# A change to a kernel

A Trainium2 kernel in raw Bass. Each change is traced through the code before it is run; then its result is given, and at the end why.

## The inputs

From the reference program:

~~~python
D_MODEL = 1024
BATCH = 1
SEQ = 512
DEPTH = 1
GLA_HEADS = 4
GLA_KEY_DIM = D_MODEL // 2
GLA_VALUE_DIM = D_MODEL
GLA_HEAD_K = GLA_KEY_DIM // GLA_HEADS
GLA_HEAD_V = GLA_VALUE_DIM // GLA_HEADS
GATE_RANK = 16
GATE_NORMALIZER = 16.0
CHUNK = 64
POOL_GROUPS = 4
POOL_WIDTH = D_MODEL // 2
POOL_GROUP_W = POOL_WIDTH // POOL_GROUPS
POOL_OUT_GROUP_W = D_MODEL // POOL_GROUPS
POOL_WINDOWS = (2, 4, 8, 16)
N_BRANCHES = 2
D_FF = -(-8 * D_MODEL // (3 * 256)) * 256
IN_WIDTH = 2 * GLA_KEY_DIM + 2 * GLA_VALUE_DIM + 2 * GATE_RANK + POOL_WIDTH + N_BRANCHES * D_MODEL
EPS = 1e-6
ATTN_HEADS = 8
ATTN_HEAD_DIM = 64
ATTN_WIDTH = ATTN_HEADS * ATTN_HEAD_DIM
DILATED_PATTERNS = ((128, 1), (512, 4), (2048, 16))
ATTN_BLOCK = 128
N_BUCKETS = 32
MAX_DISTANCE = 2048
NEG_INF = -1e30
HGRN_HEADS = 8
HGRN_KEY_DIM = 128
HGRN_VAL_DIM = 128
HGRN_FDIM = HGRN_HEADS * HGRN_KEY_DIM
HGRN_WIDTH = HGRN_HEADS * HGRN_VAL_DIM
HGRN_CHUNK = 64
_drawn_inputs = setup_inputs
def setup_inputs(seed=0):
    out = dict(first_inputs(seed))
    for name, value in second_inputs(seed + 1).items():
        if name != "x":
            out[name + "_2"] = value
    return out
def setup_inputs(seed=0):
    import zlib
    import numpy as np
    out = dict(_drawn_inputs(seed))
    spreads = {}
    factors = {'b_decay_fwd': 5.754,
     'b_decay_bwd': 5.541,
     'gla_norm': 3.584,
     'b_ada_2': 3.353,
     'norm_g_2': 2.896,
     'hgrn_onorm_g_2': 4.064,
     'hgrn_lb_2': 5.58}
    for name, (base, spread) in spreads.items():
        noise = np.random.default_rng([zlib.crc32(name.encode()), seed]).standard_normal(out[name].shape)
        drawn = base * np.exp(spread * noise) if base else spread * noise
        out[name] = __import__('jax').numpy.asarray(drawn.astype(out[name].dtype))
    for name, factor in factors.items():
        out[name] = (out[name] * factor).astype(out[name].dtype)
    return out
~~~

## The kernel

This version passes the check below. Parts that the changes do not touch are left out, as marked.

~~~python
import concourse.bass as bass
from concourse import mybir
from contextlib import ExitStack
import math
import numpy as np
P = 128
DM = 1024
# ... lines 8 to 13 stand in the diff
LR = 2 * RANK
POOL_WINDOWS = (2, 4, 8, 16)
NG = len(POOL_WINDOWS)
PAD = 8
D_FF = 2816
FT = D_FF // P
# ... lines 20 to 32 left out
C_Q, C_K, C_V, C_R = 0, 512, 1024, 2048
# ... lines 34 to 40 left out
R_NM, R_GN, R_PS, R_NF, R_BF, R_BB, R_NG2, R_ADA = 0, 8, 16, 24, 32, 36, 40, 48
R_LB0, R_LB1, R_NFIN, R_C, R_ON, R_FG = 72, 80, 88, 96, 104, 105
U_LR, U_HEAD, U_C, U_POOL, U_BR, U_OUT = 0, 1, 17, 23, 24, 28
# ... lines 44 to 59 left out
def shape_constants():
    f = np.float32
    ident = np.eye(P, dtype=f)
# ... lines 63 to 67 left out
    for lev in range(S_LEVELS):
        half = 1 << lev
# ... lines 70 to 75 left out
    for g, w in enumerate(POOL_WINDOWS):
        for c in range(PAD):
            for side, pos in ((0, c), (1, L - PAD + c)):
                lo, hi = max(pos - w // 2, 0), min(pos + w - w // 2, L)
# ... lines 80 to 94 left out
def build(nc, inp, out):
# ... lines 96 to 102 left out
    raw = at("raw", 0, [P, 2, 16 * P])
    whi = at("whi", 16, [P, 2, 16 * P], f32r)
    wlo = at("wlo", 32, [P, 2, 16 * P], f32r)
    hhi = at("hhi", 48, [P, KT, L], f32r)
    hlo = at("hlo", 64, [P, KT, L], f32r)
    xres = at("xres", 80, [P, KT, L])
    sig_ga = at("sig_ga", 80, [P, KT, L])
    S0 = 96
    ident = at("ident", S0, [P, P])
# ... lines 112 to 114 left out
    vcol = at("vcol", S0 + 1, [P, P])
# ... lines 116 to 124 left out
    xss, xrs = amax[:, 0, :], amax[:, 1, :]
# ... lines 126 to 136 left out
    xnat = at("xnat", A0 + 16, [P, TT, DM])
    grow = at("grow", A0 + 33, [KT, P])
    vrow = at("vrow", A0 + 32, [P, P])
# ... lines 140 to 143 left out
    nsq = at("nsq", A0, [P, 2, L])
# ... lines 145 to 149 left out
    wlr = at("wlr", A0 + 58, [P, KT, LR])
# ... lines 151 to 219 left out
    with ctx:
        acc = [ctx.enter_context(nc.psum_tensor(f"acc{b}", [P, L], f32)) for b in range(4)]
        M = [ctx.enter_context(nc.psum_tensor(f"mid{b}", [P, L], f32)) for b in range(4)]
# ... lines 223 to 225 left out
        s_acc_free = [sem(f"acc_free{b}") for b in range(4)]
        s_unit_in = [sem(f"unit_in{b}") for b in range(2)]
# ... lines 228 to 230 left out
        s_acc_full = sem("acc_full")
        s_x_tr = sem("x_tr")
        s_x_res = sem("x_res")
        s_x_n = sem("x_n")
        s_x_rms = sem("x_rms")
        s_x_sq = sem("x_sq")
# ... lines 237 to 325 left out
        s_n_hi = sem("n_hi")
        s_n_lo = sem("n_lo")
        s_norm_acc = sem("norm_acc")
        s_norm_hi = sem("norm_hi")
        s_norm_ht = sem("norm_ht")
        s_norm_lo = sem("norm_lo")
# ... lines 332 to 348 left out
        s_r_sig = sem("r_sig")
        s_rows_in = sem("rows_in")
        s_col_mm = sem("col_mm")
        s_cols = sem("cols")
# ... lines 353 to 355 left out
        s_unit_hi = sem("unit_hi")
        s_unit_lo = sem("unit_lo")
# ... lines 358 to 361 left out
        s_x_in = [sem(f"x_in{t}") for t in range(TT)]
# ... lines 363 to 369 left out
        s_y_act = sem("y_act")
        s_y_dve = sem("y_dve")
        s_gsq_sum = sem("gsq_sum")
        s_y_out = sem("y_out")
# ... lines 374 to 386 stand in the diff
            return M[d][:, n * DV:(n + 1) * DV] if n < 2 else M[2][:, d * DV:(d + 1) * DV]
        def cols(t, k):
            return t[:, ds(k, 1), :].rearrange("p a n -> p (a n)") if not isinstance(k, int) else t[:, k, :]
# ... lines 390 to 397 left out
        def split_hi(act, u, slot, n=16 * P, lin=None, head=False):
            act.wait_ge(s_unit_in[slot], (head_count if head else unit_count)(u, slot))
            if later(used_before(u, lin)):
                act.wait_ge(s_acc_full, used_before(u, lin))
            nc.scalar.activation(whi[:, slot, 0:n], raw[:, slot, 0:n], ACT.Copy).then_inc(s_unit_hi, 1)
        def split_lo(pool, u, slot, n=16 * P):
            pool.wait_ge(s_unit_hi, u + 1)
            nc.gpsimd.tensor_tensor(wlo[:, slot, 0:n], raw[:, slot, 0:n], whi[:, slot, 0:n].bitcast(f32),
                                    ALU.subtract).then_inc(s_unit_lo, 1)
        def unit_count(u, slot):
            if isinstance(u, int):
                return 32 * ((u + 1) // 2) if u < U_POOL else 32 * (u // 2)
            return (u - slot) * 16
# ... lines 411 to 417 stand in the diff
                h = whi[:, slot, k * ncol + j * P:k * ncol + (j + 1) * P]
                lo = wlo[:, slot, k * ncol + j * P:k * ncol + (j + 1) * P]
                nc.tensor.matmul(acc[bank][:, :], h, xh[:, k, :], start=(k == 0), stop=False)
                nc.tensor.matmul(acc[bank][:, :], h, xl[:, k, :], start=False, stop=False)
                last = nc.tensor.matmul(acc[bank][:, :], lo, xh[:, k, :], start=False, stop=(k == nk - 1))
            last.then_inc(s_acc_full, 1)
        def pe_part(bank, slot, j, k0, k1):
            for k in range(k0, k1):
                ws = slice(k * 2 * P + j * P, k * 2 * P + (j + 1) * P)
                nc.tensor.matmul(acc[bank][:, :], whi[:, slot, ws], hhi[:, k, :], start=(k == 0), stop=False)
                nc.tensor.matmul(acc[bank][:, :], whi[:, slot, ws], hlo[:, k, :], start=False, stop=False)
                last = nc.tensor.matmul(acc[bank][:, :], wlo[:, slot, ws], hhi[:, k, :], start=False,
                                        stop=(k == KT - 1))
            if k1 == KT:
                last.then_inc(s_acc_full, 1)
        def pe_values(bank, slot, pair, xh, xl):
            for t in (2 * pair, 2 * pair + 1):
                o = acc[bank][:, (t % 2) * DV:(t % 2 + 1) * DV]
                for k in range(KT):
                    h, lo = whi[:, slot, k * DV:(k + 1) * DV], wlo[:, slot, k * DV:(k + 1) * DV]
# ... lines 438 to 441 left out
            last.then_inc(s_acc_full, 1)
# ... lines 443 to 446 left out
        def TL(u0, c, per=0, i=0):
            t = first_tile(u0) + c
            if isinstance(i, int):
                t += per * i
                return t % 4, t + 1, t // 4
            return t % 4, t + 1 + i * per, t // 4 + i * (per // 4)
# ... lines 453 to 455 left out
        w_in, w_in2 = inp["w_in"][0], inp["w_in_2"][0]
# ... lines 457 to 464 left out
        def row_load(eng, name, r):
# ... lines 466 to 468 left out
            eng.dma_start(vrow[r:r + v.shape[0], :], v).then_inc(s_rows_in, 16)
        block = ctx.enter_context(nc.Block())
        @block.sync
        def _(sp):
            def load(u, slot, src, nk=KT, ncol=2 * P):
                raw_free(sp, u)
                sp.dma_start(rawk(slot, nk, ncol), src).then_inc(s_unit_in[slot], 32)
            def load_pair(u, slot, w, ca, cb):
                raw_free(sp, u)
                sp.dma_start(rawk(slot, KT, 2 * P, 0, P), kview(w, ca, P)).then_inc(s_unit_in[slot], 16)
                sp.dma_start(rawk(slot, KT, 2 * P, P, P), kview(w, cb, P)).then_inc(s_unit_in[slot], 16)
# ... lines 480 to 494 stand in the diff
            head_loads(0, 1)
            with sp.Fori(1, GLA_HEADS) as h:
                head_loads(h, h * 4 + 1)
            for j in range(2):
                load(U_C + j, j % 2, kview(w_in, C_U + j * 256, 256))
            for j in range(4):
                load(U_C + 2 + j, j % 2, kview(w_in, C_GB + j * 256, 256))
# ... lines 502 to 506 left out
            for t in range(TT):
                sp.dma_start(xnat[:, t, :], xn[t]).then_inc(s_x_in[t], 16)
# ... lines 509 to 523 left out
            def ffn_out_load(i, j):
                u, half = U_FOUT + j + i * 4, FT // 2
                raw_free(sp, u)
                src = w_fout[(j % 2) * half * P:(j % 2 + 1) * half * P, :]
                sp.dma_start(rawk(j % 2, half, P), kview(src, i * 256 + (j // 2) * P, P))\
                    .then_inc(s_unit_in[j % 2], 32)
# ... lines 530 to 549 left out
            sp.wait_ge(s_acc_full, first_tile(U_VAL) + 1)
# ... lines 551 to 565 left out
            for wide, row in ((alpha_row, alpha_dram), (gain_row, inp["final_g_2"])):
                sp.dma_start(wide[:, :], bass.AP(tensor=row.tensor, offset=0, ap=[[0, P], [1, DM]]))\
                    .then_inc(s_rows_in, 16)
# ... lines 569 to 571 left out
            for t in range(TT):
                for h, ready in ((0, s_y_act), (1, s_y_dve)):
                    sp.wait_ge(ready, t + 1)
# ... lines 575 to 578 left out
        def _(act):
            A = nc.scalar.activation
            LN_EXP = "natural_log_exp_and_others"
            act.dma_start(grow[:, :], inp["norm_mix"][0].rearrange("(r p) -> r p", p=P)).then_inc(s_first_in, 16)
            def norm_square(n, k):
                if added(n) + max(k - 1, 0) > 0:
                    act.wait_ge(s_norm_acc, added(n) + max(k - 1, 0))
                A(nsq[:, k % 2, :], xres[:, k, :], ACT.Square).then_inc(s_norm_sq, 1)
            def norm_rs(n):
# ... lines 588 to 592 left out
                A(nrs[:, :], nrs[:, :], ACT.Exp, scale=-0.5).then_inc(s_norm_rs, 1)
            def norm_hi(n):
                for k in range(KT):
                    act.wait_ge(s_norm_ht, nth(n - 1) + k + 1)
# ... lines 597 to 622 stand in the diff
            act.wait_ge(s_acc_full, full)
            A(lrT[:, :], acc[b][:, :], ACT.Copy).then_inc(s_acc_free[b], 1)
# ... lines 625 to 631 stand in the diff
            def head_evict_qk(h):
                for c, dst, sc in ((0, gq, DK ** -0.5), (1, gk, 1.0)):
                    b, full, _ = TL(U_HEAD, c, 8, h)
                    act.wait_ge(s_acc_full, full)
                    if later(h):
# ... lines 637 to 647 stand in the diff
                t = lt[:, i % 2, :]
                A(t, M[i % 4][:, :], ACT.Abs, bias=vcol[:, R_BF + i:R_BF + i + 1]).then_inc(s_la_abs, 1)
                act.wait_ge(s_la_abs, i + 1)
                A(t, t, ACT.Exp, scale=-1.0).then_inc(s_la_exp, 1)
# ... lines 652 to 657 left out
            A(small[:, 24:32], vcol[:, R_C:R_C + KT], ACT.Sigmoid).then_inc(s_csig, 1)
            def head_evict_ga(h):
                for c in range(2):
                    b, full, _ = TL(U_HEAD, 2 + c, 8, h)
                    act.wait_ge(s_acc_full, full)
                    A(cols(sig_ga, h * 2 + c), acc[b][:, :], ACT.Sigmoid).then_inc(s_acc_free[b], 1)
            def head_evict_v(h):
                for c in range(2):
                    b, full, _ = TL(U_HEAD, 4 + c, 8, h)
                    act.wait_ge(s_acc_full, full)
# ... lines 668 to 670 left out
            def head_evict_r(h):
                for c in range(2):
                    b, full, _ = TL(U_HEAD, 6 + c, 8, h)
                    act.wait_ge(s_acc_full, full)
                    if later(h):
                        act.wait_ge(s_gfin, h * 2 + 1)
                    A(gr[:, c, :], acc[b][:, :], ACT.Sigmoid).then_inc(s_r_sig, 1)
            def derive(h):
                for d in range(2):
# ... lines 680 to 685 left out
                    A(ex[:, 0, :], b, ACT.Exp, scale=1.0 / 16).then_inc(s_gex, 1)
                    A(ex[:, 1, :], b, ACT.Exp, scale=-1.0 / 16).then_inc(s_gex, 1)
                    A(gfac[:, d, 0, 1 - d::2], last[:, d::2], ACT.Exp, scale=1.0 / 16).then_inc(s_gdec, 1)
                    A(gfac[:, d, 1, d::2], last[:, 1 - d::2], ACT.Exp, scale=1.0 / 16).then_inc(s_gdec, 1)
                    act.wait_ge(s_gdf, h * 2 + d + 1)
                    A(ex[:, 2, :], ex[:, 2, :], ACT.Exp, scale=1.0 / 16).then_inc(s_gex, 1)
            def gla_kdT(g):
                for d in range(2):
                    act.wait_ge(s_kd_tr, g * 2 + d + 1)
                    A(kdT[:, d, :, :].rearrange("p t k -> p (t k)"), M[d][:, :], ACT.Copy).then_inc(s_kdT, 1)
            def gla_squares(g):
                for j in range(2):
                    act.wait_ge(s_go, g * 2 + j + 1)
                    A(ex[:, j, :], M[j][:, :], ACT.Square).then_inc(s_gsq, 1)
            def gla_sum_hi(g):
                act.wait_ge(s_gsq_sum, g * 2 + 1)
                A(exh[:, :], ex[:, 0, :], ACT.Copy).then_inc(s_gsq, 1)
            def gla_rs(g):
                nc.scalar.preload_act_table_set(LN_EXP)
                act.wait_ge(s_gsum, g + 1)
                A(ex[:, 2, :], M[2][:, :], ACT.Ln, bias=eps_col[:, :]).then_inc(s_ln, 1)
                act.wait_ge(s_ln, g + 1)
                A(ex[:, 2, :], ex[:, 2, :], ACT.Exp, scale=-0.5).then_inc(s_grs, 1)
# ... lines 709 to 717 stand in the diff
                g = h - 1
                head_split(h, 0)
                head_evict_qk(h)
                gla_kdT(g)
                head_split(h, 1)
                head_evict_ga(h)
                head_split(h, 2)
# ... lines 725 to 727 left out
                head_split(h, 3)
# ... lines 729 to 732 left out
            for j in range(2):
                split_hi(act, U_C + j + 1, (j + 1) % 2)
                for c in range(2):
                    b, full, _ = TL(U_C, 2 * j + c)
                    act.wait_ge(s_acc_full, full)
                    act.wait_ge(s_upad_zero, 1)
                    A(upad[:, 2 * j + c, PAD:PAD + L], acc[b][:, :], ACT.Copy).then_inc(s_acc_free[b], 1)
                if j == 0:
                    gla_kdT(g)
            for j in range(4):
                if j < 3:
                    split_hi(act, U_C + 3 + j, (3 + j) % 2)
                else:
                    act.wait_ge(s_pw_in, 16)
                    act.wait_ge(s_b_ready, 8)
                    A(pwhi[:, :], pwraw[:, :], ACT.Copy).then_inc(s_unit_hi, 1)
# ... lines 749 to 754 left out
                if j == 2:
                    for m in range(NG):
                        act.wait_ge(s_gfin, 2 * GLA_HEADS + 1)
                        act.wait_ge(s_pooled, m + 1)
                        A(phi[:, m, :], upad[:, m, PAD:PAD + L], ACT.Copy).then_inc(s_p_hi, 1)
                    for k in range(KT):
                        A(ohi[:, k, :], o_all[:, k, :], ACT.Copy).then_inc(s_o_hi, 1)
                for c in range(2):
                    b, full, _ = TL(U_C, 4 + 2 * j + c)
                    act.wait_ge(s_acc_full, full)
                    act.wait_ge(s_der, 6 * GLA_HEADS)
                    A(gbm[:, 2 * j + c, :], acc[b][:, :], ACT.Sigmoid).then_inc(s_acc_free[b], 1)
            for j in range(4):
                split_hi(act, U_BR + j + 1, (j + 1) % 2, lin=first_tile(U_POOL) if j == 0 else None)
                for c in range(2):
                    k = 2 * j + c
                    act.wait_ge(s_merged, k + 1)
                    A(mhi[:, k, :], sig_ga[:, k, :], ACT.Copy).then_inc(s_merge_hi, 1)
# ... lines 773 to 863 left out
            def att_exp(g):
                for m, q in enumerate(Q_ORDER):
                    n = (q + 1) * P
                    act.wait_ge(s_amax, g * TT + m + 1)
                    for a in range(2):
                        A(apr[:, a, q, 0:n], apr[:, a, q, 0:n], ACT.Exp, bias=amax[:, a, q:q + 1],
                          accum_out=aden[:, a, q:q + 1]).then_inc(s_aexp, 1)
# ... lines 871 to 1063 left out
            for t in range(TT):
# ... lines 1065 to 1073 left out
                A(ynat[:, t, 0:L], ynat[:, t, 0:L], ACT.Copy, scale=xrs[:, t:t + 1]).then_inc(s_y_act, 1)
        @block.vector
        def _(dve):
# ... lines 1077 to 1079 left out
            def dve_low(u, slot, n=16 * P):
                dve.wait_ge(s_unit_lo, u)
                dve.wait_ge(s_unit_hi, u + 1)
                V.tensor_tensor(wlo[:, slot, 0:n], raw[:, slot, 0:n], whi[:, slot, 0:n].bitcast(f32), ALU.subtract)\
                    .then_inc(s_unit_lo, 1)
# ... lines 1085 to 1097 left out
            def norm_add(n, k):
# ... lines 1099 to 1103 left out
                V.tensor_tensor(nacc[:, :], nacc[:, :], nsq[:, k % 2, :], ALU.add).then_inc(s_norm_acc, 1)
            def norm_split(n, g, rs=nrs, shift=False):
                def low(k):
                    dve.wait_ge(s_norm_hi, nth(n + 1) + k + 1)
                    h = hhi[:, k, :].bitcast(f32)
                    if shift:
                        V.scalar_tensor_tensor(hlo[:, k, :], nht[:, k % 2, :], mod[:, k:k + 1], h, ALU.add,
                                               ALU.subtract).then_inc(s_norm_lo, 1)
                    else:
                        V.tensor_tensor(hlo[:, k, :], nht[:, k % 2, :], h, ALU.subtract).then_inc(s_norm_lo, 1)
                for k in range(KT):
                    if k > 1:
                        dve.wait_ge(s_norm_lo, nth(n + 1) + k - 1)
                    V.scalar_tensor_tensor(nht[:, k % 2, :], xres[:, k, :], g(k), rs[:, :], ALU.mult, ALU.mult)\
                        .then_inc(s_norm_ht, 1)
                    if k >= 1:
                        low(k - 1)
                low(KT - 1)
            def x_square(t):
                dve.wait_ge(s_x_in[t], 16)
                V.tensor_tensor_reduce(out=nht[:, :, :].rearrange("p a n -> p (a n)"), in0=xnat[:, t, :],
                                       in1=xnat[:, t, :], scale=1.0, scalar=0.0, op0=ALU.mult, op1=ALU.add,
                                       accum_out=xss[:, t:t + 1]).then_inc(s_x_sq, 1)
# ... lines 1127 to 1144 stand in the diff
            dve.wait_ge(s_cols, 2)
            for i in range(8):
                dve.wait_ge(s_la_abs, i + 1)
                m = M[i % 4]
                V.tensor_scalar(m[:, :], m[:, :], vcol[:, R_BF + i:R_BF + i + 1], 0.0, ALU.add, ALU.min)\
# ... lines 1150 to 1152 left out
                V.tensor_tensor(m[:, :], m[:, :], lt[:, i % 2, :], ALU.subtract).then_inc(s_la, 1)
# ... lines 1154 to 1157 left out
            dve.wait_ge(s_cols, 2)
# ... lines 1159 to 1161 left out
            V.tensor_tensor(lbt[:, 3, :], lb0, lbt[:, 2, :], ALU.subtract).then_inc(s_lb, 1)
            V.tensor_tensor(lbt[:, 4, :], lb1, lbt[:, 2, :], ALU.subtract).then_inc(s_lb, 1)
            dve.wait_ge(s_csig, 1)
            V.tensor_tensor(silu_c, vcol[:, R_C:R_C + KT], small[:, 24:32], ALU.mult).then_inc(s_silu_c, 1)
# ... lines 1166 to 1174 left out
            def gla_derive(h):
                dve.wait_ge(*moved(U_HEAD, 0, 8, h))
                dve.wait_ge(*moved(U_HEAD, 1, 8, h))
# ... lines 1178 to 1192 left out
                for d in range(2):
# ... lines 1194 to 1196 left out
                    for out, src, c, done in ((qi, qe, 0, h * 6 + 3 * d + 1), (kf, kd, 1, h * 6 + 3 * d + 3)):
                        dve.wait_ge(s_der, done)
# ... lines 1199 to 1482 left out
            def hg_factors(g):
# ... lines 1484 to 1497 left out
                for lev in range(LEVELS):
                    half = 1 << lev
# ... lines 1500 to 1512 left out
                for lev in range(LEVELS):
                    half = 1 << lev
# ... lines 1515 to 1523 left out
            def hg_mask(g):
                for n in range(1, S_LEVELS + 1):
                    half = 1 << (n - 1)
# ... lines 1527 to 1589 left out
            for k in range(KT):
                dve.wait_ge(s_ob_hi, k + 1)
                V.tensor_tensor(nlo[:, k, :], ob[:, k, :], nhi[:, k, :].bitcast(f32), ALU.subtract)\
                    .then_inc(s_ob_lo, 1)
            for k in range(KT):
                b, full, _ = TL(U_BA, k)
                dve.wait_ge(s_acc_full, full)
                dve.wait_ge(*moved(U_HG, 2, 4, k))
                V.tensor_tensor(sga[:, k, :], sga[:, k, :], acc[b][:, :], ALU.mult).then_inc(s_acc_free[b], 1)
            for k in range(KT):
                b, full, free = TL(U_BB, k)
                dve.wait_ge(s_acc_full, full)
                dve.wait_ge(*moved(U_G2, k))
                V.tensor_tensor(sgb[:, k, :], sgb[:, k, :], acc[b][:, :], ALU.mult).then_inc(s_acc_free[b], 1)
# ... lines 1604 to 1610 stand in the diff
            dve.wait_ge(s_xm_nat, KT)
            def z_tile(h, t):
                b, full, free = TL(U_OUT2, h * TT + t)
                z, cs = ynat[:, t, h * L:(h + 1) * L], slice(h * L, (h + 1) * L)
                dve.wait_ge(s_acc_full, full)
# ... lines 1616 to 1629 left out
            V.tensor_scalar(xss, aden[:, 0, :], 1.0 / DM, EPS, ALU.mult, ALU.add).then_inc(s_norm_rs, 1)
# ... lines 1631 to 1634 left out
            y_second(TT - 1)
        @block.gpsimd
        def _(pool):
            nc.gpsimd.memset(vrow[:, :], 0.0).then_inc(s_pool_prep, 1)
# ... lines 1639 to 1644 stand in the diff
            for c in range(3):
                pool.dma_start(wup[c * LR:c * LR + RANK, 0, :], inp["w_decay_up_fwd"][0]).then_inc(s_wup_in, 16)
                pool.dma_start(wup[c * LR + RANK:(c + 1) * LR, 1, :], inp["w_decay_up_bwd"][0]).then_inc(s_wup_in, 16)
            pool.dma_start(mask_src[:, :, :], inp["masks"]).then_inc(s_mask_src, 16)
# ... lines 1649 to 1651 left out
            pool.wait_ge(s_wup_in, 6 * 16)
            nc.gpsimd.tensor_copy(wup3[:, :, :], wup[:, :, :]).then_inc(s_pool_prep, 1)
            pool.wait_ge(s_pool_prep, 4)
            lows = slice(2 * LR, 3 * LR)
# ... lines 1656 to 1662 stand in the diff
            with pool.Fori(0, GLA_HEADS) as i:
                split_lo(pool, i * 4 + 3, 0)
                split_lo(pool, i * 4 + 4, 1)
                split_lo(pool, i * 4 + 5, 0)
                pool.wait_ge(s_unit_lo, i * 4 + 7)
            for u in range(GLA_HEADS * 4 + 3, U_POOL):
                split_lo(pool, u, 1 - u % 2)
            pool.wait_ge(s_unit_hi, U_POOL + 1)
            nc.gpsimd.tensor_tensor(pwlo[:, :], pwraw[:, :], pwhi[:, :].bitcast(f32), ALU.subtract)\
                .then_inc(s_unit_lo, 1)
            def unit_pairs(start, end, n=16 * P):
                with pool.Fori(0, (end - start) // 2) as i:
                    split_lo(pool, i * 2 + start, 0, n)
                    split_lo(pool, i * 2 + start + 1, 1, n)
            unit_pairs(U_BR, U_FIN + 2)
            split_lo(pool, U_FIN + 2, 0)
            pool.wait_ge(s_unit_lo, U_FOUT + 2)
            unit_pairs(U_FOUT + 2, U_VAL, FT // 2 * P)
            split_lo(pool, U_VAL, 0)
            pool.wait_ge(s_unit_lo, U_VAL + 2)
            unit_pairs(U_VAL + 2, U_HG + 2)
            with pool.Fori(0, H_HEADS) as i:
                split_lo(pool, i * 2 + (U_HG + 2), 0)
                pool.wait_ge(s_unit_lo, i * 2 + (U_HG + 4))
            unit_pairs(U_G2 + 2, U_END)
        @block.tensor
        def _(pe):
# ... lines 1690 to 1695 left out
            def unit_as_ready(u0, slot, ready, base, per=2, xh=hhi, xl=hlo, nk=KT):
# ... lines 1697 to 1699 left out
                for k in range(nk):
                    pe.wait_ge(ready, base + k + 1)
                    for j, (b, free) in enumerate(banks):
# ... lines 1703 to 1708 left out
                        if k == nk - 1:
                            last.then_inc(s_acc_full, 1)
            def units(u0, n, xh=hhi, xl=hlo, nk=KT, ncol=2 * P, ready=None, base=0):
                per = ncol // P
                for m in range(n):
                    pe.wait_ge(s_unit_lo, u0 + m + 1)
# ... lines 1715 to 1719 left out
            def keep_clock(bank, n):
                for _ in range(n):
                    mm(bank[:, L - P:], ident[:, :], ident[:, :], start=True, stop=True, skip_group_check=True)
            def norm_mean(n):
# ... lines 1724 to 1726 left out
                if n == 1:
# ... lines 1728 to 1730 left out
                    keep_clock(M[0], 6)
                    pe.wait_ge(s_mid_sq, KT)
                    mm(M[1][:, :], mean_dm[:, :], fsg[:, 1, :], start=False, stop=True).then_inc(s_mid_sum, 1)
                    pe.wait_ge(s_norm_sq, nth(1) + KT)
                    mm(M[3][:, :], mean_dm[:, :], nsq[:, 0, :], start=False, stop=True).then_inc(s_norm_sum, 1)
                    keep_clock(M[0], 10)
# ... lines 1737 to 1782 stand in the diff
            mm(M[2][0:A_HEADS, 0:BW - L], relb[0:N_BUCKETS + 1, :], hot[:, L:BW], start=True, stop=True)\
                .then_inc(s_bias_mm, 1)
            def head_tiles(h, c, j):
                tile(U_HEAD, c, c // 2 % 2, j, 8, h)
            def decay(i):
                if i == 1:
                    pe.wait_ge(s_cols, 2)
                if i == 2:
                    pe.wait_ge(s_bias_row, 2)
                if i > 3:
# ... lines 1793 to 1810 stand in the diff
                    if d == 0:
                        pe.wait_ge(s_gfin, g * 2 + 1)
                        pe.wait_ge(s_b_ready, 8)
                    for t in range(TT):
                        for c in range(2):
                            cs = slice(t * P + c * CHUNK, t * P + (c + 1) * CHUNK)
                            mm(M[2 + d][c * CHUNK:(c + 1) * CHUNK, cs], ke[:, d, cs], qe[:, d, cs], start=True,
                               stop=True, skip_group_check=True)
                for t in range(TT):
                    for d in range(2):
                        near = slice(t * P + d * CHUNK, t * P + (d + 1) * CHUNK)
                        far = slice(t * P + (1 - d) * CHUNK, t * P + (2 - d) * CHUNK)
                        last = mm(M[2 + d][d * CHUNK:(d + 1) * CHUNK, far], kd[:, d, near], qe[:, d, far], start=True,
                                  stop=True, skip_group_check=True)
# ... lines 1825 to 1832 left out
            def gla_kv(g):
                pe.wait_ge(s_kdT, g * 2 + 2)
                pe.wait_ge(*moved(U_HEAD, 4, 8, g))
                pe.wait_ge(*moved(U_HEAD, 5, 8, g))
                for d in range(2):
                    for n in range(2):
                        t = n if d == 0 else TT - 1 - n
                        last = mm(state_bank(d, n), kdT[:, d, t, :], gv[:, t, :], start=True, stop=True,
                                  skip_group_check=True)
                    last.then_inc(s_kv, 1)
                pe.wait_ge(s_gmask, g * 3 + 3)
                for d in range(2):
                    t = 2 - d
                    last = mm(state_bank(d, 2), kdT[:, d, t, :], gv[:, t, :], start=True, stop=True,
                              skip_group_check=True)
                last.then_inc(s_kv, 1)
            def gla_out(g):
                pe.wait_ge(s_gst, g * 6 + 6)
                for j in range(2):
                    js = slice(j * P, (j + 1) * P)
                    for t in range(TT):
                        mm(M[j][:, t * P:(t + 1) * P], gv[:, t, js], ga_sc[:, t, :], start=(t == 0), stop=False,
                           skip_group_check=True)
# ... lines 1856 to 1871 left out
            def head_iteration(h, gla):
                g = h - 1
                if gla:
                    pe.wait_ge(s_unit_lo, h * 4 + U_HEAD + 1)
# ... lines 1876 to 1878 left out
                pe.wait_ge(s_unit_lo, h * 4 + U_HEAD + 2)
                if gla:
                    b, _, free = TL(U_HEAD, 2, 8, h)
# ... lines 1882 to 1885 left out
                else:
                    head_tiles(h, 2, 0)
                    decay(4)
                    decay(5)
# ... lines 1890 to 1902 stand in the diff
                if gla:
                    gla_sum(g)
                head_tiles(h, 7, 1)
            head_iteration(0, False)
# ... lines 1907 to 1909 left out
            pe.wait_ge(s_unit_lo, U_C + 1)
# ... lines 1911 to 1913 left out
            pe.wait_ge(s_unit_lo, U_C + 1 + 1)
# ... lines 1915 to 1921 left out
            for m in range(2, 6):
                pe.wait_ge(s_unit_lo, U_C + m + 1)
# ... lines 1924 to 1929 left out
            pe.wait_ge(s_unit_lo, U_POOL + 1)
            for gr_ in range(NG):
                pe.wait_ge(s_p_lo, gr_ + 1)
                for j in range(2):
# ... lines 1934 to 1939 left out
                    mm(acc[b][:, :], pwlo[:, ws], phi[:, gr_, :], start=False, stop=True)\
                        .then_inc(s_acc_full, 1)
            pe.wait_ge(s_o_lo, KT)
            units(U_BR, 4, ohi, olo)
            for t in range(TT):
                pe.wait_ge(s_x_in[t], 32)
            pe.wait_ge(s_gfin, 2 * GLA_HEADS + 1)
            for m in range(4):
                for k in (2 * m, 2 * m + 1):
# ... lines 1949 to 1953 left out
                    last.then_inc(s_x_tr, 1)
                units(U_OUT + m, 1, mhi, mlo, ready=s_merge_lo if m == 0 else None)
            def ada_tile(n, slot):
                pe.wait_ge(s_ada_sum, n + 1)
                mm(M[2][:, ds(n, 1)], ada[:, slot, 0, :], one_col[:, :], start=True, stop=True,
                   skip_group_check=True).then_inc(s_ada_used, 1)
# ... lines 1960 to 1975 left out
            def ffn_out(i, j):
                half = FT // 2
# ... lines 1978 to 2079 left out
            def right_halves(t, lev):
                half = 1 << lev
# ... lines 2082 to 2087 left out
            def hg_levels(g, levels):
# ... lines 2089 to 2091 left out
                for n in levels:
# ... lines 2093 to 2096 left out
                    half = 1 << max(n - 1, 0)
                    for t in range(TT):
                        if n == 0:
                            for c in range(0, P, STRIP):
                                cs = slice(t * P + c, t * P + c + STRIP)
                                last = mm(M[2][c:c + STRIP, cs], hk[:, cs], hq[:, cs], start=True, stop=True,
                                          skip_group_check=True)
                        elif n <= S_LEVELS:
                            out = M[3][:, (n - 1) * 64 + t * 16:(n - 1) * 64 + (t + 1) * 16]
                            for c in range(0, P, STRIP):
                                cs = slice(t * P + c, t * P + c + STRIP)
                                last = mm(out[c:c + STRIP, :].rearrange("p (b c) -> p b c", c=half), hw[:, n - 1, cs],
                                          right_halves(hw[:, n - 1, cs], n - 1), start=True, stop=True,
                                          skip_group_check=True)
# ... lines 2111 to 2124 left out
            def hg_out(g):
# ... lines 2126 to 2128 left out
                for t in range(TT):
                    mm(M[2][:, t * P:(t + 1) * P], hval[:, g, t, :], hsc[:, t, :], start=(t == 0), stop=False,
                       skip_group_check=True)
# ... lines 2132 to 2139 left out
            def hg_iteration(g, u0=None):
# ... lines 2141 to 2144 left out
                pe.wait_ge(s_unit_lo, u + 1)
                tile(base, 0, 0, 0, 4, h)
                tile(base, 1, 0, 1, 4, h)
                pe.wait_ge(s_unit_lo, u + 2)
# ... lines 2149 to 2164 left out
            pe.wait_ge(s_unit_lo, U_G2 + 3)
# ... lines 2166 to 2171 left out
            def mid_transposes(k):
# ... lines 2173 to 2176 left out
                for t in range(TT):
                    last = nc.tensor.transpose(M[k % 4][:, t * P:(t + 1) * P], xres[:, k, t * P:(t + 1) * P],
                                               ident[:, :])
                last.then_inc(s_x_tr, 1)
            for m in range(4):
                if m == 0:
                    pe.wait_ge(s_ob_lo, KT)
                units(U_BB + m, 1, nhi, nlo)
                mid_transposes(2 * m)
                mid_transposes(2 * m + 1)
# ... lines 2187 to 2193 stand in the diff
                        pe.wait_ge(s_acc_free[b], free)
                    ts = slice(t * P, (t + 1) * P)
                    for k in range(KT // 2):
                        kk, ws = a * KT // 2 + k, slice(k * L, (k + 1) * L)
                        mm(acc[b][:, :], hhi[:, kk, ts], whi[:, a, ws], start=(kk == 0), stop=False)
                        mm(acc[b][:, :], hhi[:, kk, ts], wlo[:, a, ws], start=False, stop=False)
                        last = mm(acc[b][:, :], hlo[:, kk, ts], whi[:, a, ws], start=False, stop=(kk == KT - 1))
                    if a == 1:
                        last.then_inc(s_acc_full, 1)
# ... lines 2203 to 2226 left out
~~~

## The check

Each version is built for the chip and then run in the instruction-level simulator with its race detector on. The run must end, and the outputs must be finite and agree with the reference within bounds. A version can fail by a data race, a semaphore race, a deadlock, NaN or inf, wrong values, a read of memory that it has not written, or a refusal by the build. The simulator fills memory that was never written with NaN and refuses most reads of bytes that still belong to an earlier tile. The race detector takes semaphore waits and drains, with what follows from them, as order. Queue order serves between TensorE's matmuls and transposes, except in the row-tile case below; on another engine it does not order a compute instruction's write after an earlier compute instruction's read, whatever the distance. It also counts as data races, when nothing orders them, two engines on one PSUM bank and 32-partition quadrant, reads included; two matmuls from different row tiles of one tiling mode into one bank and quadrant; and two Pool instructions in which different Q7 cores both read or both write the same 16 partitions, the cores being counted from each operand's start partition. A wait on an engine's compute instruction covers its earlier compute instructions. Most reads of SBUF or PSUM bytes last written under another tensor's name are refused, padding included.

## Change 1, to the kernel above

~~~diff
--- before.py
+++ after.py
@@ -8,6 +8,7 @@
 L = 512
 KT = DM // P
 TT = L // P
+HALF = L // 2
 GLA_HEADS, DK, DV, CHUNK = 4, 128, 256, 64
 NCH = L // CHUNK
 RANK = 16
@@ -374,13 +375,14 @@
         def later(n):
             return not isinstance(n, int) or n > 0
         def x_rms_done(t):
-            return (3, 5, 8, 10)[t]
+            return (3, 5, 8, 11)[t]
         def nth(n):
             return n * KT
         def added(n):
             return n * KT - (n == 2)
-        def x_bank(k):
-            return acc[k] if k < 4 else M[k - 4]
+        def half_bank(half, k):
+            bank = M[k // 2] if half == 0 else (acc[0], acc[3], M[0], M[1])[k // 2]
+            return bank[:, k % 2 * HALF:(k % 2 + 1) * HALF]
         def score_bank(q, a):
             return {3: (a, 0), 2: (2 + a, 0), 0: (2 + a, 3 * P), 1: (a, 0)}[q]
         def state_bank(d, n):
@@ -411,7 +413,7 @@
         def head_count(u, slot):
             return unit_count(u, slot) if isinstance(u, int) else (u + 1 - slot) * 16
         def raw_free(sp, u):
-            if later(u - 1):
+            if later(u - 2):
                 sp.wait_ge(s_unit_lo, u - 1)
         def pe_tile(bank, slot, j, nk, ncol, xh, xl):
             for k in range(nk):
@@ -480,15 +482,18 @@
             xn = inp["x"][0].rearrange("(t p) d -> t p d", p=P)
             sp.dma_start(ident[:, :], inp["ident"]).then_inc(s_first_in, 16)
             for t in range(TT):
+                if t == TT // 2:
+                    load_pair(1, 0, w_in, C_Q, C_K)
                 sp.dma_start(xnat[:, t, :], xn[t]).then_inc(s_x_in[t], 16)
             sp.dma_start(wlr[:, :, :], kview(w_in, C_LR, LR)).then_inc(s_lr_in, 16)
             sp.dma_start(lr_sum[:, :], inp["strip_sum"]).then_inc(s_lr_in, 16)
             def head_loads(h, u):
-                load_pair(u, 0, w_in, C_Q + h * DK, C_K + h * DK)
                 if isinstance(u, int):
                     sp.wait_ge(s_pool_prep, 3)
                     for name, r in ROWS:
                         row_load(sp, name, r)
+                else:
+                    load_pair(u, 0, w_in, C_Q + h * DK, C_K + h * DK)
                 load(u + 1, 1, kview(w_in, C_GA + h * 256, 256))
                 load(u + 2, 0, kview(w_in, C_V + h * DV, 256))
                 load(u + 3, 1, kview(w_in, C_R + h * DV, 256))
@@ -597,26 +602,37 @@
                     A(hhi[:, k, :], nht[:, k % 2, :], ACT.Identity, bias=mod[:, k:k + 1]).then_inc(s_norm_hi, 1)
             nc.scalar.preload_act_table_set(LN_EXP)
             act.wait_ge(s_consts, 1)
-            for t in range(TT):
-                if t % 2 == 0:
-                    act.wait_ge(s_x_in[t], 16)
-                    A(nsq[:, :, :].rearrange("p a n -> p (a n)"), xnat[:, t, :], ACT.Square,
-                      accum_out=xss[:, t:t + 1]).then_inc(s_x_rms, 1)
-                    act.wait_ge(s_x_rms, x_rms_done(t) - 2)
-                else:
-                    act.wait_ge(s_x_sq, t // 2 + 1)
+            def x_square(t):
+                act.wait_ge(s_x_in[t], 16)
+                A(nsq[:, :, :].rearrange("p a n -> p (a n)"), xnat[:, t, :], ACT.Square,
+                  accum_out=xss[:, t:t + 1]).then_inc(s_x_rms, 1)
+                act.wait_ge(s_x_rms, x_rms_done(t) - 2)
+            def x_rs(t):
                 A(xrs[:, t:t + 1], xss[:, t:t + 1], ACT.Ln, bias=eps_col[:, :], scale=1.0 / DM).then_inc(s_x_rms, 1)
                 act.wait_ge(s_x_rms, x_rms_done(t) - 1)
                 A(xrs[:, t:t + 1], xrs[:, t:t + 1], ACT.Exp, scale=-0.5).then_inc(s_x_rms, 1)
-                if t == 0:
-                    act.wait_ge(s_col_mm, 1)
-                    A(vcol[:, R_NM:R_NM + KT], M[0][:, 0:KT], ACT.Copy).then_inc(s_cols, 1)
+            def half_hi(half, k, done):
+                act.wait_ge(s_x_tr, half * (KT // 2) + k // 2 + 1)
+                A(hhi[:, k, half * HALF:(half + 1) * HALF], half_bank(half, k), ACT.Identity,
+                  scale=vcol[:, R_NM + k:R_NM + k + 1]).then_inc(done, 1)
+            x_square(0)
+            x_rs(0)
+            act.wait_ge(s_col_mm, 1)
+            A(vcol[:, R_NM:R_NM + KT], M[3][:, 0:KT], ACT.Copy).then_inc(s_cols, 1)
+            act.wait_ge(s_x_sq, 1)
+            x_rs(1)
             act.wait_ge(s_cols, 1)
+            for k in range(KT // 2):
+                half_hi(0, k, s_n_hi)
+            for t in range(TT // 2, TT):
+                x_square(t)
+                x_rs(t)
+            for k in range(KT // 2, KT):
+                half_hi(0, k, s_n_hi)
             for k in range(KT):
-                act.wait_ge(s_x_tr, k + 1)
-                A(hhi[:, k, :], x_bank(k)[:, :], ACT.Identity, scale=vcol[:, R_NM + k:R_NM + k + 1])\
-                    .then_inc(s_norm_hi, 1)
-            split_hi(act, 1, 0)
+                half_hi(1, k, s_norm_hi)
+            act.wait_ge(s_unit_hi, 2)
+            split_hi(act, 2, 1)
             act.wait_ge(s_col_mm, 2)
             A(vcol[:, KT:P], acc[3][:, KT:P], ACT.Copy).then_inc(s_cols, 1)
             b, full, _ = TL(U_LR, 0)
@@ -625,7 +641,6 @@
             act.wait_ge(s_bias_mm, 2)
             A(brow[:, 0:L], M[3][0:A_HEADS, :], ACT.Copy).then_inc(s_bias_row, 1)
             A(brow[:, L:BW], M[2][0:A_HEADS, 0:BW - L], ACT.Copy).then_inc(s_bias_row, 1)
-            split_hi(act, 2, 1)
             act.wait_ge(s_lr3, 1)
             A(lr3[:, :], M[0][:, :], ACT.Copy).then_inc(s_lr3, 1)
             act.wait_ge(s_cols, 2)
@@ -637,11 +652,17 @@
                         act.wait_ge(s_der, h * 6)
                     A(dst[:, :], acc[b][:, :], ACT.Copy, scale=sc).then_inc(s_acc_free[b], 1)
             for i in range(8):
-                if i == 4:
+                if i == 1:
+                    split_hi(act, 3, 0)
+                if i == 2:
                     head_evict_qk(0)
-                    split_hi(act, 3, 0)
-                if i == 7:
+                if i == 5:
                     split_hi(act, 4, 1)
+                if i == 6:
+                    for c in range(2):
+                        b, full, _ = TL(U_HEAD, 2 + c)
+                        act.wait_ge(s_acc_full, full)
+                        A(sig_ga[:, c, :], acc[b][:, :], ACT.Copy).then_inc(s_acc_free[b], 1)
                 act.wait_ge(s_up_mm, i + 1)
                 if i > 1:
                     act.wait_ge(s_la, 2 * i - 2)
@@ -709,9 +730,12 @@
             def head_split(h, j):
                 v = U_HEAD + 1 + j
                 split_hi(act, v + h * 4, (v + 1) % 2, lin=first_tile(v - 1) + h * 8, head=True)
-            head_evict_ga(0)
+            head_split(0, 3)
+            for c in range(2):
+                b, _, free = TL(U_HEAD, 2 + c)
+                act.wait_ge(s_acc_free[b], free + 1)
+                A(sig_ga[:, c, :], sig_ga[:, c, :], ACT.Sigmoid).then_inc(s_r_sig, 1)
             head_evict_v(0)
-            head_split(0, 3)
             head_evict_r(0)
             derive(0)
             with act.Fori(1, GLA_HEADS) as h:
@@ -1127,18 +1151,23 @@
             def x_normalise(t):
                 dve.wait_ge(s_x_rms, x_rms_done(t))
                 V.tensor_scalar(xnat[:, t, :], xnat[:, t, :], xrs[:, t:t + 1], None, ALU.mult).then_inc(s_x_n, 1)
+            def half_lo(half, k, ready, done):
+                dve.wait_ge(ready, k + 1)
+                hs = slice(half * HALF, (half + 1) * HALF)
+                V.scalar_tensor_tensor(hlo[:, k, hs], half_bank(half, k), vcol[:, R_NM + k:R_NM + k + 1],
+                                       hhi[:, k, hs].bitcast(f32), ALU.mult, ALU.subtract).then_inc(done, 1)
             x_square(1)
             x_normalise(0)
             x_normalise(1)
-            dve.wait_ge(s_x_sq, 1)
-            x_square(3)
+            dve.wait_ge(s_cols, 1)
+            for k in range(KT // 2):
+                half_lo(0, k, s_n_hi, s_n_lo)
             x_normalise(2)
             x_normalise(3)
-            dve.wait_ge(s_cols, 1)
+            for k in range(KT // 2, KT):
+                half_lo(0, k, s_n_hi, s_n_lo)
             for k in range(KT):
-                dve.wait_ge(s_norm_hi, k + 1)
-                V.scalar_tensor_tensor(hlo[:, k, :], x_bank(k)[:, :], vcol[:, R_NM + k:R_NM + k + 1],
-                                       hhi[:, k, :].bitcast(f32), ALU.mult, ALU.subtract).then_inc(s_norm_lo, 1)
+                half_lo(1, k, s_norm_hi, s_norm_lo)
             dve.wait_ge(s_lr3, 2)
             V.tensor_tensor(lr3[LR:2 * LR, :], M[0][LR:2 * LR, :], lr3[LR:2 * LR, :].bitcast(f32), ALU.subtract)\
                 .then_inc(s_lr3, 1)
@@ -1604,7 +1633,7 @@
                 dve.wait_ge(s_acc_free[b], free + 1)
                 dve.wait_ge(*moved(U_BA, k))
                 V.tensor_tensor(sgb[:, k, :], sgb[:, k, :], sga[:, k, :], ALU.add).then_inc(s_merge2, 1)
-                dve.wait_ge(s_n_hi, k + 1)
+                dve.wait_ge(s_n_hi, KT + k + 1)
                 V.tensor_tensor(hlo[:, k, :], sgb[:, k, :], hhi[:, k, :].bitcast(f32), ALU.subtract)\
                     .then_inc(s_n_lo, 1)
             dve.wait_ge(s_rows_in, 12 * 16 + 32)
@@ -1639,6 +1668,9 @@
             nc.gpsimd.memset(wup[:, :, :], 0.0).then_inc(s_pool_prep, 1)
             nc.gpsimd.memset(relb[:, :], 1.0).then_inc(s_pool_prep, 1)
             pool.wait_ge(s_pool_prep, 3)
+            pool.wait_ge(s_unit_in[0], 32)
+            nc.gpsimd.tensor_copy(whi[:, 0, :], raw[:, 0, :]).then_inc(s_unit_hi, 1)
+            split_lo(pool, 1, 0)
             pool.wait_ge(s_x_in[TT - 1], 16)
             pool.dma_start(relb[0:N_BUCKETS, :], inp["rel_bias_2"]).then_inc(s_bias_src, 16)
             pool.dma_start(hot[:, :], inp["hot"]).then_inc(s_bias_src, 16)
@@ -1656,7 +1688,6 @@
             nc.gpsimd.tensor_tensor(wup3[lows, :, :], wup[lows, :, :], wup3[lows, :, :].bitcast(f32), ALU.subtract)\
                 .then_inc(s_pool_prep, 1)
             pool.wait_ge(s_pool_prep, 5)
-            split_lo(pool, 1, 0)
             split_lo(pool, 2, 1)
             pool.wait_ge(s_mask_src, 16)
             nc.gpsimd.tensor_copy(masks[:, :, :], mask_src[:, :, :]).then_inc(s_masks, 1)
@@ -1737,46 +1768,64 @@
                 else:
                     mm(M[3][:, :], mean_dm[:, :], nacc[:, :], start=True, stop=True).then_inc(s_norm_sum, 1)
             pe.wait_ge(s_first_in, 32)
-            nc.tensor.transpose(M[0][:, 0:KT], grow[:, :], ident[0:KT, 0:KT]).then_inc(s_col_mm, 1)
-            for t in range(TT):
-                keep_clock(x_bank(KT - 1), (17, 0, 5, 0)[t])
+            nc.tensor.transpose(M[3][:, 0:KT], grow[:, :], ident[0:KT, 0:KT]).then_inc(s_col_mm, 1)
+            b_q, _, _ = TL(U_HEAD, 0)
+            b_k, _, _ = TL(U_HEAD, 1)
+            b_lr, _, _ = TL(U_LR, 0)
+            def x_transposes(t):
                 pe.wait_ge(s_x_n, t + 1)
                 for k in range(KT):
-                    if t == 0 and k == 4:
+                    if t == 0 and k == 6:
                         pe.wait_ge(s_cols, 1)
-                    last = nc.tensor.transpose(x_bank(k)[:, t * P:(t + 1) * P], xnat[:, t, k * P:(k + 1) * P],
-                                               ident[:, :])
-                    if t == TT - 1:
+                    if t >= 2 and k >= 4:
+                        pe.wait_ge(s_n_lo, k // 2 * 2 - 2)
+                    last = nc.tensor.transpose(half_bank(t // 2, k)[:, t % 2 * P:(t % 2 + 1) * P],
+                                               xnat[:, t, k * P:(k + 1) * P], ident[:, :])
+                    if t % 2 and k % 2:
                         last.then_inc(s_x_tr, 1)
+            def first_hi(half, k0, k1):
+                hs = slice(half * HALF, (half + 1) * HALF)
+                for k in range(k0, k1):
+                    pe.wait_ge(s_norm_lo if half else s_n_lo, k + 1)
+                    for bank, j in ((b_q, 0), (b_k, 1)):
+                        h = whi[:, 0, k * 2 * P + j * P:k * 2 * P + (j + 1) * P]
+                        mm(acc[bank][:, hs], h, hhi[:, k, hs], start=(half == 0 and k == 0), stop=False,
+                           skip_group_check=True)
+                        mm(acc[bank][:, hs], h, hlo[:, k, hs], start=False, stop=False, skip_group_check=True)
+            def first_lo(half):
+                hs = slice(half * HALF, (half + 1) * HALF)
+                for bank, j in ((b_q, 0), (b_k, 1)):
+                    for k in range(KT):
+                        lo = wlo[:, 0, k * 2 * P + j * P:k * 2 * P + (j + 1) * P]
+                        last = mm(acc[bank][:, hs], lo, hhi[:, k, hs], start=False, stop=(k == KT - 1),
+                                  skip_group_check=True)
+                    if half:
+                        last.then_inc(s_acc_full, 1)
+            keep_clock(acc[b_lr], 17)
+            x_transposes(0)
+            x_transposes(1)
+            keep_clock(acc[b_lr], 4)
+            pe.wait_ge(s_unit_hi, U_HEAD + 1)
+            first_hi(0, 0, KT // 2)
+            keep_clock(acc[b_lr], 6)
+            x_transposes(2)
+            x_transposes(3)
+            first_hi(0, KT // 2, KT)
+            pe.wait_ge(s_unit_lo, U_HEAD + 1)
+            first_lo(0)
+            first_hi(1, 0, KT // 2)
             pe.wait_ge(s_lr_in, 32)
-            b, _, _ = TL(U_LR, 0)
             strips = P // LR
-            pe.wait_ge(s_norm_lo, 1)
-            keep_clock(acc[b], 8)
             for m in range(KT // strips):
                 pe.wait_ge(s_norm_lo, (m + 1) * strips)
                 for h in (hhi, hlo):
                     for c in range(strips):
                         k = m * strips + c
-                        last = mm(acc[b][c * LR:(c + 1) * LR, :], wlr[:, k, :], h[:, k, :].bitcast(f32),
+                        last = mm(acc[b_lr][c * LR:(c + 1) * LR, :], wlr[:, k, :], h[:, k, :].bitcast(f32),
                                   start=(m == 0 and h is hhi), stop=(m == 1 and h is hlo), skip_group_check=True)
-                if m == 0:
-                    pe.wait_ge(s_rows_in, 12 * 16)
-                    nc.tensor.transpose(acc[3][:, 0:P], vrow[:, :], ident[:, :]).then_inc(s_col_mm, 1)
-                if m == 1:
-                    last.then_inc(s_acc_full, 1)
-            def first_hi(bank, j):
-                for k in range(KT):
-                    h = whi[:, 0, k * 2 * P + j * P:k * 2 * P + (j + 1) * P]
-                    mm(acc[bank][:, :], h, hhi[:, k, :], start=(k == 0), stop=False)
-                    mm(acc[bank][:, :], h, hlo[:, k, :], start=False, stop=False)
-            def first_lo(bank, j):
-                for k in range(KT):
-                    lo = wlo[:, 0, k * 2 * P + j * P:k * 2 * P + (j + 1) * P]
-                    last = mm(acc[bank][:, :], lo, hhi[:, k, :], start=False, stop=(k == KT - 1))
-                last.then_inc(s_acc_full, 1)
-            b_q, _, _ = TL(U_HEAD, 0)
-            b_k, _, _ = TL(U_HEAD, 1)
+            last.then_inc(s_acc_full, 1)
+            pe.wait_ge(s_rows_in, 12 * 16)
+            nc.tensor.transpose(acc[3][:, 0:P], vrow[:, :], ident[:, :]).then_inc(s_col_mm, 1)
             pe.wait_ge(s_bias_src, 32)
             mm(M[3][0:A_HEADS, :], relb[0:N_BUCKETS + 1, :], hot[:, 0:L], start=True, stop=True)\
                 .then_inc(s_bias_mm, 1)
@@ -1793,18 +1842,14 @@
                     pe.wait_ge(s_b_ready, i - 3)
                 mm(M[i % 4][:, :], wup3[:, i // 4, (i % 4) * P:(i % 4 + 1) * P], lr3[:, :], start=True, stop=True)\
                     .then_inc(s_up_mm, 1)
-            pe.wait_ge(s_unit_hi, U_HEAD + 1)
-            first_hi(b_q, 0)
+            first_hi(1, KT // 2, KT)
             pe.wait_ge(*moved(U_LR, 0))
             mm(M[0][:, :], lr_sum[:, :], lrT[:, :], start=True, stop=True).then_inc(s_lr3, 1)
-            first_hi(b_k, 1)
+            first_lo(1)
             pe.wait_ge(s_pool_prep, 5)
             pe.wait_ge(s_lr3, 3)
             for i in range(4):
                 decay(i)
-            pe.wait_ge(s_unit_lo, U_HEAD + 1)
-            first_lo(b_q, 0)
-            first_lo(b_k, 1)
             def gla_scores(g):
                 for d in range(2):
                     pe.wait_ge(s_der, g * 6 + 3 * d + 3)
@@ -1890,13 +1935,14 @@
                 head_tiles(h, 3, 1)
                 if not gla:
                     decay(6)
-                    decay(7)
                 if gla:
                     gla_kv(g)
                 pe.wait_ge(s_unit_lo, h * 4 + U_HEAD + 3)
                 head_values(h, 0)
                 if gla:
                     gla_out(g)
+                else:
+                    decay(7)
                 head_values(h, 1)
                 pe.wait_ge(s_unit_lo, h * 4 + U_HEAD + 4)
                 head_tiles(h, 6, 0)
@@ -2187,7 +2233,7 @@
             def out_part(h, a):
                 pe.wait_ge(s_unit_lo, U_OUT2 + 2 * h + a + 1)
                 if h == 0:
-                    pe.wait_ge(s_n_lo, (a + 1) * KT // 2)
+                    pe.wait_ge(s_n_lo, KT + (a + 1) * KT // 2)
                 for t in range(TT):
                     b, _, free = TL(U_OUT2, h * TT + t)
                     if a == 0:
~~~

### Trace

1. The hunks in diff order.
- `HALF` = 256.
- `x_rms_done` becomes (3, 5, 8, 11). `half_bank` replaces `x_bank`: two k per bank, 256 columns each, over M[0..3] for half 0 and acc[0], acc[3], M[0], M[1] for half 1.
- `raw_free`: guard `later(u - 2)`.
- SP: unit 1 is loaded between x tiles 1 and 2, on `s_unit_in[0]`.
- ACT: squares and rs of x on `s_x_rms`; `half_hi` into `hhi` with `s_n_hi` or `s_norm_hi`; `split_hi(2)` moved; column copy from M[3].
- ACT decay loop: splits and evictions moved; `sig_ga` copied raw, Sigmoid later, incrementing `s_r_sig`.
- DVE: `half_lo` into `hlo`, with `s_n_lo` or `s_norm_lo`; later `s_n_hi` wait raised by KT.
- Pool: `whi` of unit 1 by `tensor_copy`, `split_lo(1)` earlier.
- PE: transposes by halves, `first_hi`/`first_lo` by halves, strip matmuls, `decay(7)` later, `s_n_lo` wait raised by KT.

2. Counts of `s_x_rms`. `x_square(0)` gives 1, waits 1; Ln gives 2, waits 2; Exp gives 3. Tile 1 is squared on DVE; Ln 4, Exp 5. Tile 2: square 6 (wait 8-2), Ln 7, Exp 8. Tile 3: square 9 (wait 11-2), Ln 10, Exp 11. All agree with (3, 5, 8, 11).

3. Counts of `s_x_tr`. `if t % 2 and k % 2` increments at t=1 for k=1,3,5,7 (1..4) and at t=3 (5..8). `half_hi(0, 0)` waits 1, `half_hi(0, 7)` waits 4, `half_hi(1, 0)` waits 4+0+1=5, `half_hi(1, 7)` waits 8. Each wait covers both tiles of both k in that bank, so PE is off the bank when ACT first reads it.

4. Can PE write a bank of half 1 while half 0 is still read there? For k=4,5 the bank is M[0], with `pe.wait_ge(s_n_lo, k // 2 * 2 - 2)` = 2, after `half_lo(0, 1)`. For k=6,7 it is M[1], wait 4, after `half_lo(0, 3)`. DVE waited on each `s_n_hi` first, so ACT's reads are covered too. The question closes. M[3] holds the norm column first; `if t == 0 and k == 6: pe.wait_ge(s_cols, 1)` orders that.

5. Now ACT against DVE inside one bank. ACT runs
`for k in range(KT // 2): half_hi(0, k, s_n_hi)`, each waiting only on `s_x_tr, half * (KT // 2) + k // 2 + 1`. DVE runs `half_lo(0, k, s_n_hi, s_n_lo)`, each with `dve.wait_ge(ready, k + 1)`.
Trip k=0: ACT reads M[0][:, 0:256], and `s_n_hi` becomes 1. DVE passes its wait for 1 and reads M[0][:, 0:256] as `in0`.
Trip k=1: ACT needs `s_x_tr` >= 1, already met at k=0, and reads `half_bank(0, 1)` = M[0][:, 256:512].
Does anything order ACT's k=1 read with DVE's k=0 read? ACT has no wait on `s_n_lo` in `half_hi`. DVE's k=0 wait is for 1, while ACT's k=1 instruction is the one that makes it 2. Neither direction is ordered.

6. Both reads cover all 128 partitions, hence all four quadrants, of one 2 KiB bank: `bank[:, k % 2 * HALF:(k % 2 + 1) * HALF]` splits only columns. The Trainium skill's PSUM page says that a different address in the same bank and quadrant still collides, and that ScalarE-read with VectorE-read raised the collision, disjoint columns included. The check counts reads as well. The previous `x_bank(k)` gave each k its own bank, so ACT on k+1 and DVE on k were in different banks; the halves remove that separation.

7. A middle trip, to see whether another wait repairs it: k=2 and 3 share M[1]. ACT `half_hi(0, 3)` waits `s_x_tr` 2, met with k=2; DVE `half_lo(0, 2)` waits `s_n_hi` 3. Again unordered. In the second half, k=0 and 1 share acc[0]: ACT waits `s_x_tr` 5 for both, DVE waits `s_norm_hi` 1 for k=0, and ACT's k=1 read is free to overlap. The last pair, k=6 and 7 in M[1], is the same. Pairs straddling a bank edge (ACT k=2, DVE k=1) are in separate banks and harmless.
Could DVE be held by its earlier `dve.wait_ge(s_cols, 1)`? That increment precedes ACT's `half_hi(0, 0)`, so it does not place DVE behind ACT's k=1.

8. Remaining places: the accumulation of q and k. `start=(half == 0 and k == 0)` clears the whole bank's bits once. Half 1 then writes columns 256:512 with no start, where the bits are clear, so it overwrites first and accumulates afterwards. That is the skill's idiom for two groups in one bank with disjoint columns. This closes, provided b_q and b_k are not acc[0] or acc[3]; `first_tile` is left out.

9. Strip matmuls into acc[b_lr]: `pe.wait_ge(s_norm_lo, (m + 1) * strips)`, 4 at m=0 (strips = 128/32), covers the readers of acc[0] and acc[3] for k 0..3. The row transpose into acc[3] follows `s_norm_lo` 8. The bias matmuls into M[3] and M[2] follow too. `keep_clock(acc[b_lr], 6)` comes before `x_transposes(2)` on the same engine. Nothing here.

10. Unit 1: Pool waits `s_unit_in[0]` 32; `load_pair` gives 16+16 before any other load on that slot. `whi` by `tensor_copy`, then `split_lo(pool, 1, 0)` waits `s_unit_hi` 2; the first increment of `s_unit_hi` is on a left-out line, as the earlier code also needed it. ACT's `act.wait_ge(s_unit_hi, 2)` precedes `split_hi(act, 2, 1)`. `load_pair(1, ...)` skips its wait and comes before any producer in question, so no cycle appears: the x tiles 2 and 3 follow it on SP without a wait between. `s_n_hi` and `s_n_lo` now carry KT from the start, and the later printed waits add KT.

11. `sig_ga`: Copy increments `s_acc_free[b]`, and Sigmoid waits `free + 1`, after the write. The consumers of `s_r_sig` are left out, so its new counts are not judged.

12. Weighing. No deadlock or build refusal is visible in the printed lines. The fault met first is the pair ACT `half_hi(0, 1)` and DVE `half_lo(0, 0)` on M[0], repeated for every even k in both halves, unordered whatever the timing. The forecast is a race report for a PSUM bank shared by two engines.

Verdict before the run: it fails with a data race (chance of passing: 4 in 100).

### Result

The version failed with a data race.

~~~text
PsumBankConflict: PSUM bank conflict (core 0): DVE READ(mid0) and the earlier Activation READ(mid0) both use PSUM bank 4, partitions 0-31, and nothing orders them: the earlier instruction is Activation instruction #9 and engine DVE is only synchronized with Activation instructions through #8.
Prior Instruction I-553 : ACT Activation wait:S[x_tr]>=1 out=[dt.float32r@hhi_52_set+512:[[4096, 128], [1, 256]]] in=[dt.float32@mid0_set+256:[[512, 128], [1, 256]], 0, dt.float32@vcol_60_set+1:[[128, 128], [1, 1]], 0] func=ActivationFunctionType.Identity  update:S[n_hi]++1
Current Instruction I-1911 : DVE TensorScalarPtr wait:S[n_hi]>=1 out=[dt.float32r@hlo_53_set:[[4096, 128], [1, 256]]] in=[dt.float32@mid0_set:[[512, 128], [1, 256]], dt.float32@vcol_60_set:[[128, 128], [1, 1]], dt.float32@hhi_52_set:[[4096, 128], [1, 256]]] op0=AluOpType.mult reverse0=False op1=AluOpType.subtract reverse1=False apply_transpose=False is_tensor_scalar_addr=False is_scalar_tensor_tensor=True is_tensor_tensor_scan=False negate_second_output=False  update:S[n_lo]++1
~~~

## Trying a fix

Step 5 found this fault: Activation instruction #9 is `half_hi(0, 1)`, the DVE read is `half_lo(0, 0)`, and `S[n_hi]>=1` reaches only #8, both reading mid0 (bank 4). The wait in `half_lo` must count both reads of its bank, which mends every pair in both halves.

~~~diff
--- before.py
+++ after.py
@@ -1153,5 +1153,5 @@
                 V.tensor_scalar(xnat[:, t, :], xnat[:, t, :], xrs[:, t:t + 1], None, ALU.mult).then_inc(s_x_n, 1)
             def half_lo(half, k, ready, done):
-                dve.wait_ge(ready, k + 1)
+                dve.wait_ge(ready, k // 2 * 2 + 2)
                 hs = slice(half * HALF, (half + 1) * HALF)
                 V.scalar_tensor_tensor(hlo[:, k, hs], half_bank(half, k), vcol[:, R_NM + k:R_NM + k + 1],
~~~

The waits become 2, 2, 4, 4, 6, 6, 8, 8, so ACT has left a bank before DVE enters it, and ACT's next read is in another bank. `half_hi` has no wait of its own on DVE, its first four calls precede `x_square(2)`, and what it needs of DVE through PE comes earlier on DVE than the `half_lo` that waits for it, so no cycle arises. The open risk is a hidden second fault: the left-out waits on `s_r_sig` may not allow for two added increments, and the left-out first increment of `s_unit_hi` may come too late for Pool. Chance of passing: 66 in 100.

The patched version read memory that it had not written, or went out of bounds.

~~~text
RuntimeError: Attempt to read data for sbuf tensor gr_98 (id: 55) accessed memory that's uninitialized
~~~

### A second try, on top of the first

The bank conflict is gone and a fault it hid now shows: `gr_98` is read unwritten. The only printed write of `gr` is in `head_evict_r`, which adds one to `s_r_sig` per column tile, two per head. Change 1 also lets both in-place `sig_ga` Sigmoids add to `s_r_sig`, before `head_evict_r(0)`. The count is 2 while `gr` is unwritten and 4 after head 0, where the unchanged scheme expects 0 and 2. The reader is left out; likely it is DVE, waiting for 1 and 2 in head 0. No hunk raises such a wait, so every head's wait passes two counts early. The repair tried here restores the count. The increment on the Sigmoids goes: ACT runs them before `head_evict_r(0)`, whose increments cover them too.

~~~diff
--- before.py
+++ after.py
@@ -735,5 +735,5 @@
                 b, _, free = TL(U_HEAD, 2 + c)
                 act.wait_ge(s_acc_free[b], free + 1)
-                A(sig_ga[:, c, :], sig_ga[:, c, :], ACT.Sigmoid).then_inc(s_r_sig, 1)
+                A(sig_ga[:, c, :], sig_ga[:, c, :], ACT.Sigmoid)
             head_evict_v(0)
             head_evict_r(0)
~~~

With the increment gone, `s_r_sig` counts only writes of `gr`, two per head as before the change, so a left-out reader cannot pass before its tile. The risk is a left-out reader of `sig_ga` that relies only on `s_acc_free`, which now follows the raw copy; likely every reader comes after a wait on a later ACT instruction. A left-out wait written for the larger count would deadlock, but no hunk shows one. Chance of passing: 80 in 100.

The patched version passed the check.

The pass bears out both patches; the chip was not tried. They cure the two faults rather than quiet the check. Given up is the overlap of DVE's even-k read with ACT's odd-k read in one bank. The first try's "must" is too strong: "The wait in `half_lo` must count both reads" names one cure, while a wait in `half_hi` would also order them. The second try guessed at the left-out reader of `gr`; that nothing relies on the Sigmoids' own increment also rests on left-out lines, which the pass supports.

## Why change 1 failed

The deciding rule for the first fault is in the skill's PSUM page, the check's text and the message: two engines on one bank and quadrant collide, reads included. The page gives status 1004 and mostly wrong data for it, so a chip would be harmed whenever the two reads overlap in time (not run). Before the change, `x_bank(k)` gave each k its own bank.

The second fault is one of counting. A wait for at least a count does not know which instruction raised it, so a new producer on a shared semaphore, placed ahead of the old ones, can let an unchanged wait pass early. The waits on `s_r_sig` are left out: that one of them passed early is inferred from the read of unwritten `gr_98` and from the pass once only the added increment was gone. Before the change, the printed lines raised `s_r_sig` only with a write of `gr`, and the Sigmoid of `sig_ga` raised `s_acc_free` instead.

The trace in hindsight. The forecast was right. Step 5 decided it, and step 6 supplied the rule; both hold. Recounted: `s_x_tr` 1 for k=0 and 1, 5 for half 1's first pair; `s_x_rms` 3, 5, 8, 11; PE's `s_n_lo` waits 2 and 4. Step 8 rested on the left-out `first_tile` and step 10 on an unseen first increment of `s_unit_hi`; the patched version's pass bears out both. Step 11 left the consumers of `s_r_sig` unjudged, and there the second fault lay: the first failing result did not show it, and the run of the first try did.

To carry over. When a change packs tiles that different engines use into one PSUM bank, list for each access, read or write, the accesses of the other engines to that bank that may be running, and require a different bank, different 32-partition quadrants or an order between them, even if both only read disjoint columns. When a change adds an increment to a semaphore already in use, recount every wait on it.
